# A change to a kernel

A Trainium2 kernel in Tile. Each change is traced through the code before it is run; then its result is given, and at the end why.

## The inputs

From the reference program:

~~~python
D_MODEL = 2048
BATCH = 1
SEQ = 256
DEPTH = 1
HEAD_DIM = 128
D_MIX = D_MODEL
POOL_WIDTH = D_MIX // 4
N_POOL_GROUPS = 4
POOL_GROUP_DIM = POOL_WIDTH // N_POOL_GROUPS
POOL_WINDOWS = (2, 4, 8, 16)
ATTN_WIDTH = D_MIX // 2
N_ATTN_HEADS = ATTN_WIDTH // HEAD_DIM
LRU_WIDTH = D_MIX - POOL_WIDTH - ATTN_WIDTH
N_LRU_BLOCKS = 4
LRU_BLOCK_DIM = LRU_WIDTH // N_LRU_BLOCKS
LRU_CONV_WIDTH = 4
LRU_C = 8.0
D_FF = ((8 * D_MODEL // 3 + 255) // 256) * 256
FFN_CONV_WIDTH = 3
Q_BLOCK = 128
N_IN = POOL_WIDTH + 3 * ATTN_WIDTH + N_ATTN_HEADS + 2 * LRU_WIDTH
EPS = 1e-6
DEPTH_2 = 2
CHUNK = 64
N_MEM = 256
N_BRANCH = 4
BRANCH_WIDTH = D_MODEL // 4
N_HEADS = BRANCH_WIDTH // HEAD_DIM
IDX_HEADS = 8
IDX_DIM = 64
TOPK_MAX = 256
ROPE_BASE = 10000.0
W = BRANCH_WIDTH
SPLIT_SIZES = (W, W, W, W, IDX_HEADS * IDX_DIM, IDX_DIM, IDX_HEADS,
               W, W, W, W,
               W, W, W, W,
               W, W,
               N_BRANCH * D_MODEL)
def setup_inputs(seed=0):
    out = dict(first_inputs(seed))
    for name, value in second_inputs(seed + 1).items():
        if name != "x":
            out[name + "_2"] = value
    return out
def setup_inputs(seed=0):
    import zlib
    import numpy as np
    out = dict(_drawn_inputs(seed))
    spreads = {}
    factors = {'lru_conv_b': 4.928,
     'lru_ba': 23.192,
     'lru_bi': 8.0,
     'ffn_conv_b': 7.256,
     'qk_norm_g_2': 8.0,
     'ret_norm_g_2': 5.935,
     'hgrn_norm_g_2': 5.833}
    for name, (base, spread) in spreads.items():
        noise = np.random.default_rng([zlib.crc32(name.encode()), seed]).standard_normal(out[name].shape)
        drawn = base * np.exp(spread * noise) if base else spread * noise
        out[name] = jnp.asarray(drawn.astype(out[name].dtype))
    for name, factor in factors.items():
        out[name] = (out[name] * factor).astype(out[name].dtype)
    return out
~~~

## The kernel

This version passes the check below. Parts that the changes do not touch are left out, as marked.

~~~python
import math
from contextlib import ExitStack
import numpy as np
import concourse.bass as bass
import concourse.tile as tile
from concourse import mybir
from concourse._compat import with_exitstack
F32 = mybir.dt.float32
F32R = mybir.dt.float32r
I32 = mybir.dt.int32
AF = mybir.ActivationFunctionType
ALU = mybir.AluOpType
AX = mybir.AxisListType
D = 2048
S = 256
EPS = 1e-6
NF = 44
HEADS = 4
QK = 128 ** -0.5
_COLS = [
    ("c", 16), ("g_mix", 16), ("g_ffn", 16), ("lam", 4), ("lcw", 16), ("lcb", 4), ("lba", 4), ("lbi", 4),
    ("psc", 4), ("fcw", 3 * NF), ("fcb", NF), ("bf", 8),
    ("ng", 32), ("qkg", 8), ("retg", 8), ("hgg", 8), ("lbl", 8), ("badac", 64),
]
_OFF = {}
_o = 0
for _n, _w in _COLS:
    _OFF[_n] = _o
    _o += _w
NCOLS = _o
CH_IN2 = ["cf", "cq", "ci", "cz", "aq", "ak", "av", "az", "qi", "bq", "bk", "bv", "bz", "mq", "mz"]
OFF_IN2 = {
    "aq": 0, "ak": 512, "av": 1024, "az": 1536, "qi": 2048, "bq": 2632, "bk": 3144, "bv": 3656, "bz": 4168,
    "cf": 4680, "ci": 5192, "cq": 5704, "cz": 6216, "mq": 6728, "mz": 7240,
}
NT4 = 30
NT2 = 5
LEVELS = [1, 2, 4, 8, 16, 32, 64]
@with_exitstack
def tile_body(ctx, tc, a, out, parts=("b1", "l0", "l1")):
    nc = tc.nc
    V, A, G, PE = nc.vector, nc.scalar, nc.gpsimd, nc.tensor
    const = ctx.enter_context(tc.tile_pool(name="const", bufs=1))
    big = ctx.enter_context(tc.tile_pool(name="big", bufs=NT4))
    raw_p = ctx.enter_context(tc.tile_pool(name="raw", bufs=3))
    wt_p = ctx.enter_context(tc.tile_pool(name="wt", bufs=3))
    t2_p = ctx.enter_context(tc.tile_pool(name="t2", bufs=NT2))
    sm_p = ctx.enter_context(tc.tile_pool(name="sm", bufs=24))
    ps_g = ctx.enter_context(tc.tile_pool(name="ps_g", bufs=4, space=bass.MemoryType.PSUM))
    ps_s = ctx.enter_context(tc.tile_pool(name="ps_s", bufs=4, space=bass.MemoryType.PSUM))
    def t4(shape, name, dt=F32):
        return big.tile([128] + list(shape), dt, tag="t4", name=name)
    def t2(shape, name, dt=F32):
        return t2_p.tile([128] + list(shape), dt, tag="t2", name=name)
    def sm(n, name):
        return sm_p.tile([128, n], F32, tag="sm", name=name)
    def pg(shape, name):
        return ps_g.tile([128] + list(shape), F32, tag="g", name=name)
    def pss(shape, name):
        return ps_s.tile([128] + list(shape), F32, tag="s", name=name)
    def mm(o, l, r, start, stop):
        PE.matmul(o, l, r, start=start, stop=stop, skip_group_check=True)
    cols = const.tile([128, NCOLS], F32, name="cols")
    kc = const.tile([128, 7 * 128], F32, name="kc")
    rope_c = const.tile([128, 2, 2, 128], F32, name="rope_c")
    nc.sync.dma_start(cols, a["cols"])
    nc.sync.dma_start(kc, a["kc"])
    def col(name, i=0, n=1):
        o = _OFF[name] + i
        return cols[:, o:o + n]
    ident = kc[:, 0:128]
    tri = kc[:, 128:256]
    ones = kc[:, 256:384]
    cmask = kc[:, 384:640]
    shift = kc[:, 640:896]
    half = const.tile([128, 8], F32, name="half")
    V.memset(half, -0.5)
    x = [const.tile([128, 2, 512], F32, name=f"x{i}") for i in range(4)]
    for i in range(4):
        nc.sync.dma_start(x[i], a["x"][i])
    nc.sync.dma_start(rope_c, a["rope"])
    P_DMA = 600
    P_SPLIT = 150
    def raw_load(src, shape):
        r = raw_p.tile([128] + list(shape), F32, tag="raw", name="raw")
        with tc.high_priority(offset=P_DMA):
            nc.sync.dma_start(r, src)
        return r
    def split(src, shape):
        h = wt_p.tile([128] + list(shape), F32R, tag="wh", name="wh")
        l = wt_p.tile([128] + list(shape), F32R, tag="wl", name="wl")
        with tc.high_priority(offset=P_SPLIT):
            A.activation(h, src, AF.Copy)
            V.tensor_tensor(l, src, h.bitcast(F32), ALU.subtract)
        return h, l
    def weights(src, nk):
        for g in range(0, nk, 4):
            r = raw_load(src[:, g:g + 4, :], [4, 512])
            for j in range(0, 4, 2):
                h, l = split(r[:, j:j + 2, :], [2, 512])
                for i in range(2):
                    yield g + j + i, h[:, i, :], l[:, i, :]
    def gemm_x(act, src, nk, name, step=None, w=512):
        ps = [pg([512], f"{name}{t}") for t in range(2)]
        for k, h, l in weights(src, nk):
            xh, xl = act(k)
            for t in range(2):
                ts = slice(t * 128, t * 128 + 128)
                mm(ps[t], xh[:, ts], h, k == 0, False)
                mm(ps[t], xh[:, ts], l, False, False)
                mm(ps[t], xl[:, ts], h, False, k == nk - 1)
            if step is not None and k % 4 == 3:
                step()
        return ps
    def gemm_w(act, src, nk, name, step=None):
        ps = [pg([2, 256], f"{name}{t}") for t in range(2)]
        for k, h, l in weights(src, nk):
            xh, xl = act(k)
            for b in range(4):
                o = ps[b // 2][:, b % 2, :]
                bs = slice(b * 128, b * 128 + 128)
                mm(o, h[:, bs], xh, k == 0 and b % 2 == 0, False)
                mm(o, l[:, bs], xh, False, False)
                mm(o, h[:, bs], xl, False, k == nk - 1)
            if step is not None and k % 4 == 3:
                step()
        return ps
    class Act:
        def __init__(self, n, name):
            self.hi = [None] * n
            self.lo = [None] * n
            self.name = name
        def alloc(self, i):
            if self.hi[i] is None:
                self.hi[i] = t4([4, 256], f"{self.name}h{i}", F32R)
                self.lo[i] = t4([4, 256], f"{self.name}l{i}", F32R)
        def __call__(self, k):
            return self.hi[k // 4][:, k % 4, :], self.lo[k // 4][:, k % 4, :]
        def parts(self, k, n):
            self.alloc(k // 4)
            s = slice(k % 4, k % 4 + n)
            return self.hi[k // 4][:, s, :], self.lo[k // 4][:, s, :]
    def act_from(dst, k, n, src, scale=None):
        h, l = dst.parts(k, n)
        if scale is None:
            A.activation(h, src, AF.Copy)
            V.tensor_tensor(l, src, h.bitcast(F32), ALU.subtract)
        else:
            A.activation(h, src, AF.Copy, scale=scale)
            V.scalar_tensor_tensor(l, src, scale, h.bitcast(F32), op0=ALU.mult, op1=ALU.subtract)
    def chunk_to_act(dst, c, xc, scale):
        for j in range(2):
            p = pss([2, 256], "tp")
            for i in range(2):
                f = (2 * j + i) * 128
                for t in range(2):
                    PE.transpose(p[:, i, t * 128:t * 128 + 128], xc[:, t, f:f + 128], ident)
            k = 4 * c + 2 * j
            s = scale(k)
            if isinstance(s, float):
                act_from(dst, k, 2, p, s)
            else:
                for i in range(2):
                    act_from(dst, k + i, 1, p[:, i:i + 1, :], scale(k + i))
    def rsqrt(dst, ss, n, mul, add):
        v = sm(n, "rsv")
        G.tensor_scalar(v, ss, mul, add, op0=ALU.mult, op1=ALU.add)
        G.tensor_tensor(dst, v, half[:, 0:n], ALU.pow)
    def sumsq_x(name):
        q = sm(8, name)
        for c in range(4):
            for t in range(2):
                z = t2([512], "sq")
                A.activation(z, x[c][:, t, :], AF.Square, accum_out=q[:, t * 4 + c:t * 4 + c + 1])
        r = sm(2, name + "r")
        V.tensor_reduce(r, q.rearrange("p (t c) -> p t c", t=2), axis=AX.X, op=ALU.add)
        return r
    def log1p_exp_neg_abs(dst, src, n):
        e = sm(n, "l1e")
        A.activation(e, src, AF.Abs)
        A.activation(e, e, AF.Exp, scale=-1.0)
        z = sm(n, "l1z")
        V.tensor_scalar(z, e, 2.0, None, op0=ALU.add)
        V.reciprocal(z, z)
        V.tensor_tensor(z, e, z, ALU.mult)
        q = sm(n, "l1q")
        V.tensor_tensor(q, z, z, ALU.mult)
        p = sm(n, "l1p")
        V.tensor_scalar(p, q, 1.0 / 17.0, None, op0=ALU.mult)
        for d in (15.0, 13.0, 11.0, 9.0, 7.0, 5.0, 3.0):
            V.scalar_tensor_tensor(p, p, 1.0 / d, q, op0=ALU.add, op1=ALU.mult)
        V.scalar_tensor_tensor(p, p, 1.0, z, op0=ALU.add, op1=ALU.mult)
        V.tensor_scalar(dst, p, 2.0, None, op0=ALU.mult)
    memkv = {}
    def spread(todo, groups):
        n, due = len(todo), [0.0]
        def step(rest=False):
            due[0] += n / groups
            while todo and (rest or due[0] >= 1.0):
                due[0] -= 1.0
                todo.pop(0)()
        return step
    def mem_layer(l, act, step=None, between=None):
        kp = gemm_x(act, a["w_mem"][l, 0], 16, "mk", step)
        mk = t4([2, 512], f"mk{l}")
        for t in range(2):
            A.activation(mk[:, t, :], kp[t], AF.Copy)
        kT = head_norm_T(mk, col("qkg", l * 4 + 3), f"mkT{l}")
        if between is not None:
            between()
        vp = gemm_x(act, a["w_mem"][l, 1], 16, "mv", step)
        mv = t4([2, 512], f"mv{l}")
        for t in range(2):
            A.activation(mv[:, t, :], vp[t], AF.Copy)
        memkv[l] = (kT, mv)
    def head_rstd(src, name, factor=1.0):
        ss = sm(8, name)
        for t in range(2):
            z = t2([512], "hsq")
            A.activation(z, src[t], AF.Square)
            V.tensor_reduce(ss[:, t * 4:t * 4 + 4], z.rearrange("p (h d) -> p h d", h=4), axis=AX.X, op=ALU.add)
        r = sm(8, name + "r")
        f2 = 1.0 / (factor * factor)
        rsqrt(r, ss, 8, f2 / 128.0, f2 * EPS)
        return r
    def bc_heads(r, t0, nt):
        return r[:, t0 * 4:(t0 + nt) * 4].unsqueeze(2).to_broadcast([128, nt * 4, 128])
    def heads_T(src, dst, g=None):
        for j in range(2):
            p = pss([2, 256], "hT")
            for i in range(2):
                h = 2 * j + i
                for t in range(2):
                    PE.transpose(p[:, i, t * 128:t * 128 + 128], src[:, t, h * 128:h * 128 + 128], ident)
            A.activation(dst[:, 2 * j:2 * j + 2, :], p, AF.Copy, scale=1.0 if g is None else g)
    def head_norm_T(src, g, name):
        r = head_rstd([src[:, t, :] for t in range(2)], name + "n")
        s8 = src.rearrange("p t (h d) -> p (t h) d", h=4)
        V.tensor_tensor(s8, s8, bc_heads(r, 0, 2), ALU.mult)
        dst = t4([4, 256], name)
        heads_T(src, dst, g)
        return dst
    def block1():
        cs = sm(16, "cs")
        A.activation(cs, col("c", 0, 16), AF.Tanh, scale=0.5)
        V.scalar_tensor_tensor(cs, cs, 1.0, col("c", 0, 16), op0=ALU.add, op1=ALU.mult)
        V.tensor_scalar(cs, cs, 0.5, None, op0=ALU.mult)
        csb = cs.unsqueeze(2).to_broadcast([128, 16, 128])
        accs = {}
        def ada_begin(s):
            accs[s] = [t4([1024], f"acc{s}_{i}") for i in range(2)]
        def ada_step(s, k):
            r = raw_load(a["w_ada"][k * 128:k * 128 + 128, s * D:s * D + D], [D])
            for i in range(2):
                w = r[:, i * 1024:i * 1024 + 1024]
                if k == 0:
                    V.tensor_scalar(accs[s][i], w, cs[:, 0:1], None, op0=ALU.mult)
                else:
                    V.scalar_tensor_tensor(accs[s][i], w, cs[:, k:k + 1], accs[s][i], op0=ALU.mult, op1=ALU.add)
        def ada_cols(s):
            o = sm(16, "adac")
            for b in range(0, 16, 4):
                p = pss([4, 128], "adap")
                for i in range(4):
                    f = (b + i) % 8 * 128
                    PE.transpose(p[:, i, :], accs[s][b // 8][:, f:f + 128], ident)
                V.tensor_reduce(o[:, b:b + 4], p, axis=AX.X, op=ALU.add)
            return o
        def bias_row(s, i):
            row = t2([512], "brow")
            o = (s == 5) * D + i * 512
            nc.scalar.dma_start(row, a["brows"][:, o:o + 512].to_broadcast([128, 512]))
            return row
        def ada_rows(s):
            t = [t4([2, 512], f"gt{s}_{i}") for i in range(2)]
            for i in range(4):
                p = pss([512], "adar")
                mm(p, ones, accs[s][i // 2][:, i % 2 * 512:i % 2 * 512 + 512], True, True)
                V.tensor_tensor(t[i // 2][:, i % 2, :], p, bias_row(s, i), ALU.add)
            return t
        gt1 = []
        gt1_p = [None]
        def gt1_step(n):
            i, g = divmod(n, 4)
            if n == 0:
                gt1.extend(t4([2, 512], f"gt2_{j}") for j in range(2))
            r = raw_load(a["w_gt1"][i][:, 4 * g:4 * g + 4, :], [4, 512])
            if g == 0:
                gt1_p[0] = pss([512], "gt1p")
            for k in range(4):
                mm(gt1_p[0], csb[:, 4 * g + k, :], r[:, k, :], g == 0 and k == 0, g == 3 and k == 3)
            if g == 3:
                V.tensor_tensor(gt1[i // 2][:, i % 2, :], gt1_p[0], bias_row(2, i), ALU.add)
        def mod_cols(g, s_sh, s_sc, name):
            order = (0, 1, 3, 4)
            gs = sm(16, name + "g")
            p = ada_cols(s_sc)
            V.scalar_tensor_tensor(gs, p, 1.0, col("badac", 16 * order.index(s_sc), 16), op0=ALU.add, op1=ALU.add)
            V.tensor_tensor(gs, gs, g, ALU.mult)
            sh = sm(16, name + "s")
            p = ada_cols(s_sh)
            V.tensor_tensor(sh, p, col("badac", 16 * order.index(s_sh), 16), ALU.add)
            return gs, sh
        mem = Act(4, "mem")
        for i in range(4):
            r = raw_load(a["memT"][:, 4 * i:4 * i + 4, :], [4, 256])
            act_from(mem, 4 * i, 4, r)
        ada_begin(1)
        ada_begin(0)
        step0 = spread([lambda s=s, k=k: ada_step(s, k) for k in range(16) for s in (1, 0)], 12)
        mem_layer(0, mem, step0)
        gsh = []
        def last_mem(step=None):
            if not gsh:
                step0(True)
                gsh.append(mod_cols(col("g_mix", 0, 16), 0, 1, "m1"))
        mem_layer(1, mem, step0, last_mem)
        del mem
        sp = sm(4, "sp")
        log1p_exp_neg_abs(sp, col("lam", 0, 4), 4)
        nl = sm(4, "nl")
        V.tensor_scalar(nl, col("lam", 0, 4), -1.0, 0.0, op0=ALU.mult, op1=ALU.max)
        V.tensor_tensor(sp, sp, nl, ALU.add)
        sp_a, sp_t = sm(4, "spa"), sm(4, "spt")
        V.tensor_scalar(sp_a, sp, -8.0, None, op0=ALU.mult)
        V.tensor_scalar(sp_t, sp, 8.0, None, op0=ALU.mult)
        nba, hbi = sm(4, "nba"), sm(4, "hbi")
        V.tensor_scalar(nba, col("lba", 0, 4), -1.0, None, op0=ALU.mult)
        V.tensor_scalar(hbi, col("lbi", 0, 4), 0.5, None, op0=ALU.mult)
        def modulated(gs, sh, name):
            ss = sumsq_x(name + "q")
            rs = sm(2, name + "r")
            rsqrt(rs, ss, 2, 1.0 / D, EPS)
            h = Act(4, name)
            for c in range(4):
                xn = t4([2, 512], "xn")
                for t in range(2):
                    A.activation(xn[:, t, :], x[c][:, t, :], AF.Copy, scale=rs[:, t:t + 1])
                for j in range(2):
                    p = pss([2, 256], "tp")
                    for i in range(2):
                        f = (2 * j + i) * 128
                        for t in range(2):
                            PE.transpose(p[:, i, t * 128:t * 128 + 128], xn[:, t, f:f + 128], ident)
                    k = 4 * c + 2 * j
                    tmp = t2([2, 256], "hm")
                    for i in range(2):
                        A.activation(tmp[:, i, :], p[:, i, :], AF.Identity, scale=gs[:, k + i:k + i + 1], bias=sh[:, k + i:k + i + 1])
                    act_from(h, k, 2, tmp)
            return h
        h = modulated(*gsh[0], "h1")
        ada_begin(4)
        ada_begin(3)
        step_gt1 = spread([lambda n=n: gt1_step(n) for n in range(16)], 34)
        step_mod = spread([lambda s=s, k=k: ada_step(s, k) for k in range(16) for s in (4, 3)], 48)
        def step1():
            step_gt1()
            step_mod()
        y = Act(4, "y")
        lx = t4([4, 256], "lx")
        p = gemm_w(h, a["win1"][0], 16, "lx", step1)
        for j in range(2):
            A.activation(lx[:, 2 * j:2 * j + 2, :], p[j], AF.Copy)
        xc = t4([4, 256], "xc")
        for b in range(4):
            A.activation(xc[:, b, :], lx[:, b, :], AF.Identity, scale=col("lcw", 12 + b), bias=col("lcb", b))
            for n in (1, 2, 3):
                V.scalar_tensor_tensor(xc[:, b, n:], lx[:, b, 0:256 - n], col("lcw", 4 * (3 - n) + b), xc[:, b, n:],
                                       op0=ALU.mult, op1=ALU.add)
        lw = t4([8, 128], "lw")
        nc.scalar.dma_start(lw, a["lruw"])
        gr = t4([4, 256], "gr")
        gi = t4([4, 256], "gi")
        for w, (dst, bias, f, s) in enumerate(((gr, nba, AF.Exp, -1.0), (gi, hbi, AF.Tanh, 0.5))):
            for j in range(2):
                p = pss([2, 256], "lg")
                for i in range(2):
                    b = 2 * j + i
                    mm(p[:, i, :], lw[:, w * 4 + b, :], xc[:, b, :], True, True)
                for i in range(2):
                    b = 2 * j + i
                    A.activation(dst[:, b, :], p[:, i, :], f, scale=s, bias=bias[:, b:b + 1])
        V.tensor_scalar(gr, gr, 1.0, None, op0=ALU.add)
        V.reciprocal(gr, gr)
        la = t4([4, 256], "la")
        lt = t4([4, 256], "lt")
        for b in range(4):
            A.activation(la[:, b, :], gr[:, b, :], AF.Exp, scale=sp_a[:, b:b + 1])
            A.activation(lt[:, b, :], gr[:, b, :], AF.Tanh, scale=sp_t[:, b:b + 1])
        u = gr
        V.tensor_tensor(u, la, la, ALU.mult)
        V.scalar_tensor_tensor(u, u, 1.0, lt, op0=ALU.add, op1=ALU.mult)
        A.activation(u, u, AF.Sqrt, scale=0.25)
        V.scalar_tensor_tensor(gi, gi, 1.0, xc, op0=ALU.add, op1=ALU.mult)
        V.tensor_tensor(u, u, gi, ALU.mult)
        hs = gi
        for b in range(4):
            V.tensor_tensor_scan(hs[:, b, :], la[:, b, :], u[:, b, :], 0.0, op0=ALU.mult, op1=ALU.add)
        p = gemm_w(h, a["win1"][1], 16, "ly", step1)
        ly = lx
        yq = lt
        for j in range(2):
            A.activation(ly[:, 2 * j:2 * j + 2, :], p[j], AF.Copy)
        A.activation(yq, ly, AF.Square)
        V.tensor_scalar(yq, yq, 0.044715, 1.0, op0=ALU.mult, op1=ALU.add)
        V.tensor_tensor(yq, yq, ly, ALU.mult)
        A.activation(yq, yq, AF.Tanh, scale=math.sqrt(2.0 / math.pi))
        V.scalar_tensor_tensor(yq, yq, 1.0, ly, op0=ALU.add, op1=ALU.mult)
        V.tensor_tensor(yq, yq, hs, ALU.mult)
        act_from(y, 12, 4, yq, 0.5)
        qT = [t4([4, 256], f"qT{i}") for i in range(2)]
        kT = [t4([4, 256], f"kT{i}") for i in range(2)]
        for i in range(2):
            p = gemm_w(h, a["win1"][2 + i], 16, "q", step1)
            for j in range(2):
                A.activation(qT[i][:, 2 * j:2 * j + 2, :], p[j], AF.Copy, scale=QK)
        for i in range(2):
            p = gemm_w(h, a["win1"][4 + i], 16, "k", step1)
            for j in range(2):
                A.activation(kT[i][:, 2 * j:2 * j + 2, :], p[j], AF.Copy)
        zf = forget_logits(h)
        lf = sm(16, "lf")
        fx = sm(16, "fx")
        V.tensor_tensor(fx.rearrange("p (t h) -> p t h", t=2), zf[:, :, 0:8],
                        col("bf", 0, 8).unsqueeze(1).to_broadcast([128, 2, 8]), ALU.add)
        log1p_exp_neg_abs(lf, fx, 16)
        V.scalar_tensor_tensor(lf, fx, 0.0, lf, op0=ALU.min, op1=ALU.subtract)
        p = pss([16], "F")
        mm(p[:, 0:8], tri, lf[:, 0:8], True, True)
        mm(p[:, 8:16], ones, lf[:, 0:8], True, False)
        mm(p[:, 8:16], tri, lf[:, 8:16], False, True)
        Fc = sm(16, "Fc")
        V.tensor_copy(Fc, p)
        p = pss([256], "FT")
        for t in range(2):
            PE.transpose(p[0:8, t * 128:t * 128 + 128], Fc[:, t * 8:t * 8 + 8], ident)
        nFT = t2([256], "nFT")
        G.memset(nFT, 0.0)
        A.activation(nFT[0:8, :], p[0:8, :], AF.Copy, scale=-1.0)
        sel = t4([8, 128], "sel")
        nc.scalar.dma_start(sel, a["sel"])
        p = gemm_w(h, a["win1"][6], 16, "pool", step1)
        up = t4([4, 256], "up")
        for j in range(2):
            A.activation(up[:, 2 * j:2 * j + 2, :], p[j], AF.Copy)
        pw = t4([8, 128], "pw")
        nc.scalar.dma_start(pw[:, 0:4, :], a["poolw"])
        rc = t4([4, 256], "rc")
        nc.scalar.dma_start(rc, a["poolrc"])
        pa = t4([4, 256], "pa")
        pb = t4([4, 256], "pb")
        src, dst = up, pa
        for g in range(4):
            n = 1 << g
            V.tensor_copy(dst[:, g:, 0:n], src[:, g:, 0:n])
            V.tensor_tensor(dst[:, g:, n:], src[:, g:, n:], src[:, g:, 0:256 - n], ALU.add)
            V.tensor_tensor(rc[:, g, :], rc[:, g, :], dst[:, g, :], ALU.mult)
            src, dst = dst, (pb if dst is pa else pa)
        V.tensor_tensor(rc, rc, up, ALU.subtract)
        for j in range(2):
            p = pss([2, 256], "py")
            for i in range(2):
                g = 2 * j + i
                mm(p[:, i, :], pw[:, g, :], rc[:, g, :], True, True)
            for i in range(2):
                act_from(y, 2 * j + i, 1, p[:, i:i + 1, :], col("psc", 2 * j + i))
        v = [t4([2, 512], f"v{i}") for i in range(2)]
        def values(i):
            p = gemm_x(h, a["win1"][7 + i], 16, "v", step1)
            for t in range(2):
                A.activation(v[i][:, t, :], p[t], AF.Copy)
        PT = {}
        def scores(hd):
            i, j = divmod(hd, 4)
            q_, k_ = qT[i][:, j, :], kT[i][:, j, :]
            p = pss([384], "sc")
            mm(p[:, 0:128], q_[:, 0:128], k_[:, 0:128], True, False)
            mm(p[:, 0:128], sel[:, hd, :], nFT[:, 0:128], False, True)
            mm(p[:, 128:384], q_[:, 128:256], k_, True, False)
            mm(p[:, 128:384], sel[:, hd, :], nFT, False, True)
            s_ = t2([384], "fs")
            V.scalar_tensor_tensor(s_[:, 0:128], p[:, 0:128], Fc[:, hd:hd + 1], cmask[:, 128:256], op0=ALU.add, op1=ALU.add)
            V.scalar_tensor_tensor(s_[:, 128:384], p[:, 128:384], Fc[:, 8 + hd:9 + hd], cmask, op0=ALU.add, op1=ALU.add)
            m_ = sm(4, "fm")
            V.tensor_reduce(m_[:, 0:1], s_[:, 0:128], axis=AX.X, op=ALU.max, negate=True)
            V.tensor_reduce(m_[:, 1:2], s_[:, 128:384], axis=AX.X, op=ALU.max, negate=True)
            A.activation(s_[:, 0:128], s_[:, 0:128], AF.Exp, bias=m_[:, 0:1], accum_out=m_[:, 2:3])
            A.activation(s_[:, 128:384], s_[:, 128:384], AF.Exp, bias=m_[:, 1:2], accum_out=m_[:, 3:4])
            V.reciprocal(m_[:, 2:4], m_[:, 2:4])
            G.tensor_scalar(s_[:, 0:128], s_[:, 0:128], m_[:, 2:3], None, op0=ALU.mult)
            G.tensor_scalar(s_[:, 128:384], s_[:, 128:384], m_[:, 3:4], None, op0=ALU.mult)
            p = pss([384], "pt")
            PE.transpose(p[:, 0:128], s_[:, 0:128], ident)
            PE.transpose(p[:, 128:256], s_[:, 128:256], ident)
            PE.transpose(p[:, 256:384], s_[:, 256:384], ident)
            t_ = t2([384], "PT")
            A.activation(t_, p, AF.Copy)
            PT[hd] = t_
        def pv(hp):
            p = pss([2, 256], "pv")
            for i in range(2):
                hd = 2 * hp + i
                vi, vj = divmod(hd, 4)
                vv = v[vi][:, :, vj * 128:vj * 128 + 128]
                mm(p[:, i, :], vv[:, 0, :], PT[hd][:, 0:256], True, False)
                mm(p[:, i, 128:256], vv[:, 1, :], PT[hd][:, 256:384], False, True)
            act_from(y, 4 + 2 * hp, 2, p)
        for i in range(2):
            values(i)
            for hp in range(2):
                for j in range(2):
                    scores(4 * i + 2 * hp + j)
                pv(2 * i + hp)
        step_gt1(True)
        del h
        gt = gt1
        for c in range(4):
            p = gemm_x(y, a["wo1"][c], 16, "wo", step_mod)
            for t in range(2):
                z = t2([512], "wz")
                V.tensor_tensor(z, p[t], gt[c // 2][:, c % 2, :], ALU.mult)
                V.tensor_tensor(x[c][:, t, :], x[c][:, t, :], z, ALU.add)
        step_mod(True)
        h = modulated(*mod_cols(col("g_ffn", 0, 16), 3, 4, "m2"), "h2")
        ada_begin(5)
        step2 = spread([lambda k=k: ada_step(5, k) for k in range(16)], 46)
        halves = [range(0, 12), range(12, 22)]
        for hf, pairs in enumerate(halves):
            gT = Act(6, f"gT{hf}")
            for n, c in enumerate(pairs):
                p = gemm_w(h, a["wgu"][c], 16, "gu", step2)
                ga = t2([2, 256], "ga")
                gt_ = t2([2, 256], "gt_")
                for i in range(2):
                    j = 2 * c + i
                    g_ = p[i][:, 0, :]
                    A.activation(ga[:, i, :], g_, AF.Identity, scale=col("fcw", 2 * NF + j), bias=col("fcb", j))
                    V.scalar_tensor_tensor(ga[:, i, 1:], g_[:, 0:255], col("fcw", NF + j), ga[:, i, 1:], op0=ALU.mult, op1=ALU.add)
                    V.scalar_tensor_tensor(ga[:, i, 2:], g_[:, 0:254], col("fcw", j), ga[:, i, 2:], op0=ALU.mult, op1=ALU.add)
                A.activation(gt_, ga, AF.Tanh, scale=0.5)
                V.scalar_tensor_tensor(ga, gt_, 1.0, ga, op0=ALU.add, op1=ALU.mult)
                for i in range(2):
                    V.tensor_tensor(ga[:, i, :], ga[:, i, :], p[i][:, 1, :], ALU.mult)
                act_from(gT, 2 * n, 2, ga, 0.5)
            nk = 2 * len(pairs)
            if hf == 0:
                step2(True)
                gt2 = ada_rows(5)
            for c in range(4):
                p = gemm_x(gT, a["wdn"][c][:, 24 * hf:24 * hf + nk, :], nk, "dn")
                for t in range(2):
                    z = t2([512], "wz")
                    V.tensor_tensor(z, p[t], gt2[c // 2][:, c % 2, :], ALU.mult)
                    V.tensor_tensor(x[c][:, t, :], x[c][:, t, :], z, ALU.add)
    def forget_logits(act):
        r = sm_p.tile([128, 128], F32, tag="swr", name="swr", bufs=1)
        nc.scalar.dma_start(r, a["wf1"])
        wh = sm_p.tile([128, 128], F32R, tag="swh", name="swh", bufs=1)
        wl = sm_p.tile([128, 128], F32R, tag="swl", name="swl", bufs=1)
# ... lines 560 to 562 left out
        for k in range(16):
# ... lines 564 to 567 left out
            mm(p[0:8, :], wh[:, ks], xl, False, k == 15)
        z = t2([256], "zfs")
        G.memset(z, 0.0)
        A.activation(z[0:8, :], p[0:8, :], AF.Copy)
# ... lines 572 to 575 left out
    lbA = const.tile([128, 8], F32, name="lbA")
    lbB = const.tile([128, 8], F32, name="lbB")
# ... lines 578 to 595 left out
    def layer_entry(l, first):
        h = Act(4, f"h{l}x")
        rr = const.tile([128, 2], F32, name=f"rr{l}")
        rh = const.tile([128, 2], F32, name=f"rh{l}")
        if first:
# ... lines 601 to 605 left out
            for c in range(4):
                for t in range(2):
                    z = t2([512], "sq")
                    A.activation(z, x[c][:, t, :], AF.Square, accum_out=q1[:, t * 4 + c:t * 4 + c + 1])
                    V.tensor_tensor(x[c][:, t, :], x[c][:, t, :], fg[c // 2][:, c % 2, :], ALU.mult)
                    z = t2([512], "sq")
                    A.activation(z, x[c][:, t, :], AF.Square, accum_out=q2[:, t * 4 + c:t * 4 + c + 1])
                chunk_to_act(h, c, x[c], lambda k: col("ng", l * 16 + k))
            s1, s2, r1 = sm(2, "s1"), sm(2, "s2"), sm(2, "r1")
            V.tensor_reduce(s1, q1.rearrange("p (t c) -> p t c", t=2), axis=AX.X, op=ALU.add)
# ... lines 616 to 621 left out
            for c in range(4):
                for t in range(2):
                    V.tensor_scalar(x[c][:, t, :], x[c][:, t, :], r1[:, t:t + 1], None, op0=ALU.mult)
        else:
            q1 = sm(8, "q1")
            for c in range(4):
                for t in range(2):
                    z = t2([512], "sq")
                    A.activation(z, x[c][:, t, :], AF.Square, accum_out=q1[:, t * 4 + c:t * 4 + c + 1])
                chunk_to_act(h, c, x[c], lambda k: col("ng", l * 16 + k))
            s1 = sm(2, "s1")
            V.tensor_reduce(s1, q1.rearrange("p (t c) -> p t c", t=2), axis=AX.X, op=ALU.add)
            rsqrt(rr, s1, 2, 1.0 / D, EPS)
        V.tensor_scalar(rh, rr, 0.5, None, op0=ALU.mult)
        return h, rr, rh
    def layer(l, h, rr, rh):
        rb = t2([2, 128], "rb")
        for t in range(2):
            V.tensor_copy(rb[:, t, :], rr[:, t:t + 1].to_broadcast([128, 128]))
# ... lines 641 to 643 left out
        rrow = sm_p.tile([128, 256], F32, tag="rrow", name="rrow", bufs=1)
        A.activation(rrow, p, AF.Copy)
        rrow2 = rrow.unsqueeze(1).to_broadcast([128, 2, 256])
        def src(name):
            return a["win2"][l, CH_IN2.index(name)]
        def in_x(name):
            p = gemm_x(h, src(name), 16, name)
            o = t4([2, 512], f"{name}{l}")
            for t in range(2):
                A.activation(o[:, t, :], p[t], AF.Copy, scale=rr[:, t:t + 1])
            return o
        def in_silu(name):
            p = gemm_x(h, src(name), 16, name)
            o = t4([2, 512], f"{name}{l}")
            for t in range(2):
                z = t2([512], "zt")
                A.activation(z, p[t], AF.Tanh, scale=rh[:, t:t + 1])
                A.activation(o[:, t, :], p[t], AF.Copy, scale=rr[:, t:t + 1])
                V.scalar_tensor_tensor(o[:, t, :], z, 1.0, o[:, t, :], op0=ALU.add, op1=ALU.mult)
            return o
        def in_w(name):
            p = gemm_w(h, src(name), 16, name)
            o = t4([4, 256], f"{name}{l}")
            for j in range(2):
                V.tensor_tensor(o[:, 2 * j:2 * j + 2, :], p[j], rrow2, ALU.mult)
            return o
        def to_branch(br, g=None):
            b = Act(1, f"br{l}")
            for j in range(2):
# ... lines 673 to 677 left out
                if g is None:
                    act_from(b, 2 * j, 2, p)
                else:
                    for i in range(2):
                        act_from(b, 2 * j + i, 1, p[:, i:i + 1, :], g(2 * j + i))
            return b
        def normed_branch(o, sz, g):
            r = head_rstd(o, f"nb{l}", factor=0.5)
            br = t4([2, 512], f"nbr{l}")
            for t in range(2):
                V.tensor_tensor(br[:, t, :], o[t], sz[:, t, :], ALU.mult)
            b8 = br.rearrange("p t (h d) -> p (t h) d", h=4)
            V.tensor_tensor(b8, b8, bc_heads(r, 0, 2), ALU.mult)
            return to_branch(br, g)
        def softmax_pv(scores, v, sz, nk):
            br = t4([2, 512], f"sbr{l}")
            for t in range(2):
# ... lines 695 to 697 left out
                for j in range(2):
                    s_ = scores(t, j)
                    V.tensor_reduce(su[:, 2 * j:2 * j + 2], s_, axis=AX.X, op=ALU.max, negate=True)
                    e = t2([2, n * 128], "ex")
                    for i in range(2):
                        hd = 2 * j + i
# ... lines 704 to 720 left out
        def mix_c():
# ... lines 722 to 733 left out
            AT = t4([2, 4, 128], "AT")
# ... lines 735 to 741 left out
            for n, b in enumerate(LEVELS):
                V.tensor_tensor(qt, q, f, ALU.mult)
                if b == 1:
                    kk_ = kin
                else:
                    V.tensor_tensor(kt, kin, Gs, ALU.mult)
                    kk_ = kt
# ... lines 749 to 762 left out
            for hd in range(4):
                mm(p[:, hd, :], kt[:, hd, 0:128], qt[:, hd, 128:256], True, True)
            Ax = t2([4, 128], "AX")
            A.activation(Ax, p, AF.Copy)
            ci = in_x("ci")
            sz = in_silu("cz")
            o = [pss([512], "co") for _ in range(2)]
            for t in range(2):
                for hd in range(4):
                    hs_ = slice(hd * 128, hd * 128 + 128)
                    mm(o[t][:, hs_], AT[:, t, hd, :], ci[:, t, hs_], True, t == 0)
                    if t == 1:
                        mm(o[t][:, hs_], Ax[:, hd, :], ci[:, 0, hs_], False, True)
            return normed_branch(o, sz, lambda hd: col("hgg", l * 4 + hd))
        def mix_a():
            kp = pss([256], "ki")
            for g in range(2):
                r = raw_load(a["wki2"][l][:, g * 8:g * 8 + 8, :], [8, 128])
                for j in range(2):
                    wh, wl = split(r[:, 4 * j:4 * j + 4, :], [4, 128])
                    for i in range(4):
# ... lines 784 to 787 left out
                        mm(kp, wh[:, i, :], xl, False, k == 15)
            kw = t2([256], "kw")
            V.tensor_tensor(kw, kp, rrow, ALU.mult)
            p = pss([2, 128], "wiT")
# ... lines 792 to 796 left out
            for i in range(2):
                mm(p[:, i, :], shift[:, i * 128:i * 128 + 128], kw, True, True)
            ki = t2([2, 256], "ki")
            A.activation(ki, p, AF.Copy)
            qi = in_w("qi")
            score = [t2([256], f"score{t}") for t in range(2)]
            for t in range(2):
                n = 128 * (t + 1)
                for j in range(2):
                    for b in range(2):
                        p = pss([2, n], "ix")
                        for i in range(2):
                            mm(p[:, i, :], qi[:, 2 * j + b, t * 128:t * 128 + 128], ki[:, i, 0:n], True, True)
                        z = t2([2, n], "ixr")
                        A.activation(z, p, AF.Relu, scale=0.125)
                        for i in range(2):
                            hd = 4 * j + 2 * b + i
                            w_ = ws[:, t * 8 + hd:t * 8 + hd + 1]
                            if hd == 0:
                                V.tensor_scalar(score[t][:, 0:n], z[:, i, :], w_, None, op0=ALU.mult)
                            else:
                                V.scalar_tensor_tensor(score[t][:, 0:n], z[:, i, :], w_, score[t][:, 0:n], op0=ALU.mult, op1=ALU.add)
                V.memset(score[t][0:64, n - 64:n], -3.0e38)
# ... lines 820 to 832 left out
            def scores(t, j):
                n = 128 * (t + 1)
                p = pss([2, n], "as")
                for i in range(2):
                    mm(p[:, i, :], qT[:, 2 * j + i, t * 128:t * 128 + 128], kT[:, 2 * j + i, 0:n], True, True)
                s_ = t2([2, n], "asm")
                V.tensor_tensor(s_, p, score[t][:, 0:n].unsqueeze(1).to_broadcast([128, 2, n]), ALU.add)
                return s_
            return softmax_pv(scores, av, sz, lambda t: t + 1)
        def mix_b():
            def roped(name, kn):
# ... lines 844 to 859 left out
            dec0 = t4([4, 256], "dec0")
            dec1 = t2([4, 128], "dec1")
            nc.scalar.dma_start(dec0, a["dec0"])
            nc.scalar.dma_start(dec1, a["dec1"])
# ... lines 864 to 877 left out
            for t in range(2):
                for hd in range(4):
                    hs_ = slice(hd * 128, hd * 128 + 128)
                    mm(o[t][:, hs_], s0[:, hd, t * 128:t * 128 + 128], bv[:, 0, hs_], True, t == 0)
                    if t == 1:
                        mm(o[t][:, hs_], s1[:, hd, :], bv[:, 1, hs_], False, True)
            return normed_branch(o, sz, lambda hd: col("retg", l * 4 + hd))
        def mix_m():
            kT, mv = memkv[l]
# ... lines 887 to 891 left out
            def scores(t, j):
                p = pss([2, 256], "ms")
                for i in range(2):
                    mm(p[:, i, :], qT[:, 2 * j + i, t * 128:t * 128 + 128], kT[:, 2 * j + i, :], True, True)
                return p
            return softmax_pv(scores, mv, sz, lambda t: 2)
        merged = [None] * 4
        def gates(n, c):
            p = gemm_x(h, a["wgate2"][l, n, c], 16, "gate")
            sg = t4([2, 512], f"sg{l}")
            for t in range(2):
                A.activation(sg[:, t, :], p[t], AF.Tanh, scale=rh[:, t:t + 1])
            return sg
        def prod(n, c, sg, br, first):
            p = gemm_x(br, a["wbr2"][l, n, c], 4, "prod")
            if first:
                merged[c] = t4([2, 512], f"mg{l}")
            for t in range(2):
                if first:
                    V.scalar_tensor_tensor(merged[c][:, t, :], sg[:, t, :], 1.0, p[t], op0=ALU.add, op1=ALU.mult)
                else:
                    z = t2([512], "pz")
                    V.scalar_tensor_tensor(z, sg[:, t, :], 1.0, p[t], op0=ALU.add, op1=ALU.mult)
                    G.tensor_tensor(merged[c][:, t, :], merged[c][:, t, :], z, ALU.add)
        mixes = [(2, mix_c), (0, mix_a), (1, mix_b), (3, mix_m)]
        br = mixes[0][1]()
        for m, (n, _) in enumerate(mixes):
            nxt = mixes[m + 1][1]() if m + 1 < 4 else None
            sgs = [gates(n, c) for c in range(4)]
            for c in range(4):
# ... lines 922 to 924 left out
        for c in range(4):
            chunk_to_act(mT, c, merged[c], lambda k: 0.5)
        for c in range(4):
            p = gemm_x(mT, a["wo2"][l, c], 16, "wo2")
            for t in range(2):
                V.tensor_tensor(x[c][:, t, :], x[c][:, t, :], p[t], ALU.add)
    if "b1" in parts:
        block1()
    else:
        mem = Act(4, "mem")
        for i in range(4):
# ... lines 936 to 943 left out
    for l in range(2):
        if f"l{l}" in parts:
            h, rr, rh = layer_entry(l, l == 0 and "nofg" not in parts)
            layer(l, h, rr, rh)
    for c in range(4):
        nc.sync.dma_start(out.rearrange("o (t p) d -> p (o t) d", p=128)[:, :, c * 512:c * 512 + 512], x[c])
def _pack(w, n=512):
    k, m = w.shape
    return np.ascontiguousarray(w.reshape(k // 128, 128, m // n, n).transpose(2, 1, 0, 3))
def _colmat(v):
    return v.reshape(-1, 128).T
def prepare(i):
# ... lines 956 to 973 left out
    a["kc"] = np.concatenate([
        (s == t).astype(f32), (s <= t).astype(f32), np.ones((128, 128), f32),
        np.zeros((128, 128), f32), np.where(t <= s, 0.0, -1e30).astype(f32),
        ((s == t) & (s < 64)).astype(f32), (s + 64 == t).astype(f32),
# ... lines 978 to 1022 left out
def kernel(**inputs):
# ... lines 1024 to 1029 left out
    for name, v in prepare(inputs).items():
        arrays[f"in_{name}_dram"] = v
        args[name] = nc.dram_tensor(f"in_{name}_dram", v.shape, _mybir.dt.from_np(v.dtype), kind="ExternalInput").ap()
    out = nc.dram_tensor("out_0_dram", (1, S, D), F32, kind="ExternalOutput").ap()
# ... lines 1034 to 1038 left out
~~~

## The check

Each version is built for the chip and then run in the instruction-level simulator with its race detector on. The run must end, and the outputs must be finite and agree with the reference within bounds. A version can fail by a data race, a semaphore race, a deadlock, NaN or inf, wrong values, a read of memory that it has not written, or a refusal by the build. The simulator fills memory that was never written with NaN and refuses most reads of bytes that still belong to an earlier tile. Tile gives a tile its slot at its first write; tiles of one tag take their slots in the order in which the code first writes them, while other ready work may be reordered; a deadlock over slots is found when the kernel is built.

## Change 1, to the kernel above

~~~diff
--- before.py
+++ after.py
@@ -33,8 +33,14 @@
     "aq": 0, "ak": 512, "av": 1024, "az": 1536, "qi": 2048, "bq": 2632, "bk": 3144, "bv": 3656, "bz": 4168,
     "cf": 4680, "ci": 5192, "cq": 5704, "cz": 6216, "mq": 6728, "mz": 7240,
 }
-NT4 = 30
+NT4 = 24
 NT2 = 5
+NRAW = 3
+NWT = 6
+GT1_PE = (0,)
+P_DMA = 600
+P_SPLIT = 150
+FILL = (34, 48)
 LEVELS = [1, 2, 4, 8, 16, 32, 64]
 @with_exitstack
 def tile_body(ctx, tc, a, out, parts=("b1", "l0", "l1")):
@@ -42,8 +48,8 @@
     V, A, G, PE = nc.vector, nc.scalar, nc.gpsimd, nc.tensor
     const = ctx.enter_context(tc.tile_pool(name="const", bufs=1))
     big = ctx.enter_context(tc.tile_pool(name="big", bufs=NT4))
-    raw_p = ctx.enter_context(tc.tile_pool(name="raw", bufs=3))
-    wt_p = ctx.enter_context(tc.tile_pool(name="wt", bufs=3))
+    raw_p = ctx.enter_context(tc.tile_pool(name="raw", bufs=NRAW))
+    wt_p = ctx.enter_context(tc.tile_pool(name="wt", bufs=NWT))
     t2_p = ctx.enter_context(tc.tile_pool(name="t2", bufs=NT2))
     sm_p = ctx.enter_context(tc.tile_pool(name="sm", bufs=24))
     ps_g = ctx.enter_context(tc.tile_pool(name="ps_g", bufs=4, space=bass.MemoryType.PSUM))
@@ -79,8 +85,6 @@
     for i in range(4):
         nc.sync.dma_start(x[i], a["x"][i])
     nc.sync.dma_start(rope_c, a["rope"])
-    P_DMA = 600
-    P_SPLIT = 150
     def raw_load(src, shape):
         r = raw_p.tile([128] + list(shape), F32, tag="raw", name="raw")
         with tc.high_priority(offset=P_DMA):
@@ -279,18 +283,29 @@
                 V.tensor_tensor(t[i // 2][:, i % 2, :], p, bias_row(s, i), ALU.add)
             return t
         gt1 = []
-        gt1_p = [None]
+        gt1_a = [None, None]
         def gt1_step(n):
             i, g = divmod(n, 4)
             if n == 0:
                 gt1.extend(t4([2, 512], f"gt2_{j}") for j in range(2))
             r = raw_load(a["w_gt1"][i][:, 4 * g:4 * g + 4, :], [4, 512])
+            on_pe = i in GT1_PE
             if g == 0:
-                gt1_p[0] = pss([512], "gt1p")
+                gt1_a[0] = pss([512], "gt1p") if on_pe else t2([512], "gt1a")
             for k in range(4):
-                mm(gt1_p[0], csb[:, 4 * g + k, :], r[:, k, :], g == 0 and k == 0, g == 3 and k == 3)
+                kk = 4 * g + k
+                if on_pe:
+                    mm(gt1_a[0], csb[:, kk, :], r[:, k, :], kk == 0, kk == 15)
+                elif kk == 0:
+                    V.tensor_scalar(gt1_a[0], r[:, k, :], cs[:, 0:1], None, op0=ALU.mult)
+                else:
+                    V.scalar_tensor_tensor(gt1_a[0], r[:, k, :], cs[:, kk:kk + 1], gt1_a[0], op0=ALU.mult, op1=ALU.add)
             if g == 3:
-                V.tensor_tensor(gt1[i // 2][:, i % 2, :], gt1_p[0], bias_row(2, i), ALU.add)
+                p = gt1_a[0]
+                if not on_pe:
+                    p = pss([512], "gt1p")
+                    mm(p, ones, gt1_a[0], True, True)
+                V.tensor_tensor(gt1[i // 2][:, i % 2, :], p, bias_row(2, i), ALU.add)
         def mod_cols(g, s_sh, s_sc, name):
             order = (0, 1, 3, 4)
             gs = sm(16, name + "g")
@@ -351,8 +366,8 @@
         h = modulated(*gsh[0], "h1")
         ada_begin(4)
         ada_begin(3)
-        step_gt1 = spread([lambda n=n: gt1_step(n) for n in range(16)], 34)
-        step_mod = spread([lambda s=s, k=k: ada_step(s, k) for k in range(16) for s in (4, 3)], 48)
+        step_gt1 = spread([lambda n=n: gt1_step(n) for n in range(16)], FILL[0])
+        step_mod = spread([lambda s=s, k=k: ada_step(s, k) for k in range(16) for s in (4, 3)], FILL[1])
         def step1():
             step_gt1()
             step_mod()
~~~

### Trace

1. The diff, hunk by hunk.
 - Constants: `NT4` 30 to 24 (slots of tag "t4"), `NRAW = 3`, `NWT = 6`, `GT1_PE = (0,)`, `P_DMA`, `P_SPLIT`, `FILL`.
 - Pools: `raw` keeps 3 slots; `wt` (tags "wh", "wl") goes from 3 to 6.
 - `P_DMA` and `P_SPLIT` move to module level with the same values.
 - `gt1_step`: strip i = 0 stays on the tensor engine in a "gt1p" PSUM tile. Strips 1 to 3 accumulate on Vector in a "t2" tile, which a `ones` matmul then sums into a late "gt1p" tile.
 - `spread` takes 34 and 48 from `FILL`.

2. Space. A "t4" tile is 4*256*4 = 4096 bytes per partition, so 6 fewer slots free 24576 bytes. A "wh" or "wl" tile is 2*512*4 = 4096 bytes, so 3 more slots on each of two tags take 24576 bytes. The sum is unchanged, so no space refusal arises from this.

3. Moved names. `raw_load` and `split` read `P_DMA` and `P_SPLIT` at call time and now find them at module level, still 600 and 150. `FILL[0]` and `FILL[1]` equal the old literals, so the filler pace is the same.

4. Arithmetic of the new path. The old path summed cs[p,kk]*r[p,k,col] over kk and p through `csb`, giving the same row on every output partition. The new path sums over kk on Vector: `tensor_scalar` at kk = 0, then `scalar_tensor_tensor` for 1 to 15. Then `mm(p, ones, gt1_a[0], True, True)` sums over p. The value is the same up to rounding. The operands are fp32 in SBUF, the output is 512 fp32, one bank, and `[128,1]` scalars from `cs` are legal on Vector. `cs` is written before any step.

5. Does the in-place accumulator race? Each `scalar_tensor_tensor` reads what the previous one wrote on the same engine. The Trainium skill warns that the drain alone does not make such a read safe, but here Tile tracks the read-after-write on that tile and generates the wait. Closed by that tracking.

6. Can the long-lived "gt1a" starve tag "t2", with 5 slots? `step_gt1` gains 16/34 = 0.47 per call. Strip 3 (n = 12 to 15) runs about calls 26 to 34, so it is open during the first `scores`. The peak there in code order is `nFT`, "gt1a", PT of the first head, and "fs" or PT of the second head: 4. That fits. "brow" comes at g = 3 inside a gemm, when "fs" is already dead. No cycle shows here.

7. PSUM tag "s", 4 slots: strip 0 holds one as before, and strips 1 to 3 hold one only briefly. This is lighter than before.

8. Now "t4" at 24 slots. Which tiles must be live together in `block1`, counting from first write to last access? Early: `mem` 8, `accs[1]` and `accs[0]` 4, growing to `memkv` 4 plus `mk` 1, gives 17 at most. It fits.

9. LRU stretch. After `modulated`: `h` 8, `memkv` 4 (read only in `layer`, by `kT, mv = memkv[l]`), `accs[4]` and `accs[3]` 4. That is 16. `gt2_0` is first written at n = 3, about call 9, and so not yet. `lx`, `xc`, `gr`, `gi`, `la`, `lt` bring 22, with `lw` already dead. It fits.

10. After `act_from(y, 12, 4, ...)`: `h` 8, `memkv` 4, accumulators 4, y[3] hi and lo 2 = 18. `qT` 2 and `kT` 2 make 22. `gt2_0` is written during the q gemms at call 9: 23. `sel` is loaded before the pool gemm: 24. All slots are taken. `forget_logits` is partly left out; nothing printed in it uses "t4", and any such tile would only raise the count.

11. Pool gemm, calls 25 to 28. Twelve pops need 12*34/16 = 25.5, so call 26 runs n = 11 and first writes `gt2_1` in `V.tensor_tensor(gt1[i // 2]...)`: tile 25. Then follow `up` 26, `pw` 27, `rc` 28, `pa` 29 and `pb` 30. `pw` is read by the "py" matmuls, and `rc` and `up` by the window loop, whose first trip writes `pa` and second `pb`. The count reaches exactly 30, the old `NT4`, which agrees with the passing version.

12. Can any of the 24 holders end before tile 25 is written?
 - `memkv`: read in the later layers, no.
 - `accs[4]`, `accs[3]`: last read in `mod_cols` after the wo gemms, which come later in every tag's order.
 - y[3]: last read by `gemm_x(y, a["wo1"][c], ...)`.
 - `gt2_0`: read after those gemms.
 - `qT`, `kT`, `sel`: last read in `scores(7)`. Its "sc" tile of tag "s" comes after the "py" tiles, whose matmuls need `pw` and `rc`, tiles 27 and 28.
 - `h`: last read in `values(1)`. Tag "g" has 4 slots; the pool gemm takes 2, drained only into `up` (26), and `values(0)` takes 2, drained only into `v`, later still. So `values(1)` gets no bank.
 Every release waits on a tile that itself waits for a release.

13. Does reordering open a way out? Tiles of one tag are first written in code order, so `v` or y tiles cannot jump ahead of tile 25, and nothing but a release can supply a slot. Even if `gt2_1` were counted elsewhere, the pool stage needs 30 live tiles against 24. The cycle holds on every schedule.

14. Weighing. The Vector path for strips 1 to 3, the t2 pressure and the wider weight pool all close. The cut to 24 "t4" slots does not: the pool stretch of `block1` needs 30 at once. The forecast is a slot deadlock, expected when the kernel is built, before any value is computed.

Verdict before the run: it deadlocks (chance of passing: 3 in 100).

### Result

The version deadlocked.

~~~text
DeadlockException: Deadlock detected!
Tile gt2_1_1267 (needed by I-2948, InstTensorTensor from kernel.py::308) is waiting for a slot of tag 't4' of pool 'big' (bufs=24); all of that tag's slots are held by acc3_0_1083, acc3_1_1084, acc4_0_1081, acc4_1_1082, gt2_0_1266, h1h0_992, h1h1_1017, h1h2_1042, h1h3_1067, h1l0_993, h1l1_1018, h1l2_1043, h1l3_1068, kT0_1673, kT1_1674, mkT0_322, mkT1_713, mv0_517, mv1_923, qT0_1671, qT1_1672, sel_2814, yh3_1667, yl3_1668.
Tile v0_3388 (needed by I-3396, InstMatmult from kernel.py::68) is waiting for a slot of tag 'g' of pool 'ps_g' (bufs=4); all of that tag's slots are held by pool0_2816, pool1_2817, v0_3120, v1_3121.
Tile wh_3513 (needed by I-3515, InstActivation from kernel.py::97) is waiting for a slot of tag 'wh' (without tag= or offset=, a tile's tag is its name) of pool 'wt' (bufs=6); all of that tag's slots are held by wh_3392, wh_3408, wh_3426, wh_3442, wh_3464, wh_3480.
Tile raw_3725 (needed by I-3726, InstDMACopy from kernel.py::91) is waiting for a slot of tag 'raw' (without tag= or offset=, a tile's tag is its name) of pool 'raw' (bufs=3); all of that tag's slots are held by raw_3511, raw_3653, raw_3691.
If the tiles on a line above must be live at the same time, raise bufs= for their tag or give some of them another tag.
  line 1049, in kernel: with _tile.TileContext(nc) as tc:
~~~

## Trying a fix

Steps 10 to 13 found it: `gt2_1`, tile 25, finds 24 `t4` holders named, and the pool stretch needs 30. `NT4` must return to 30; its 24576 bytes were spent on `NWT`, so the two lines go back together. The Vector strips stay.

~~~diff
--- before.py
+++ after.py
@@ -34,8 +34,8 @@
     "cf": 4680, "ci": 5192, "cq": 5704, "cz": 6216, "mq": 6728, "mz": 7240,
 }
-NT4 = 24
+NT4 = 30
 NT2 = 5
 NRAW = 3
-NWT = 6
+NWT = 3
 GT1_PE = (0,)
 P_DMA = 600
~~~

Thirty `t4` slots meet the pool stretch exactly, and pv(0) also reaches 30 with `y[1]`. The space total is the passing version's. The new risk is `t2`: in code order `nFT`, `gt1a` and two `PT` take four of the five slots, and the left-out part of `forget_logits` overlaps strip 2. The first-write order otherwise leaves no cycle, and the Vector sums differ only by rounding, so a pass is likely. Chance of passing: 92 in 100.

The patched version passed the check.

The run confirms that `NT4` 30 with `NWT` 3 cures the fault in the simulator, and that the Vector strips fit five `t2` slots; the patched version was not run on a chip. It gives up the whole wider weight pool. "the pool stretch needs 30" and "`NT4` must return to 30" are false: that is the count in code order, and by the printed code 26 slots already break this wait. No run shows another place to mend.

## Why change 1 failed

The deciding rule comes from the check's text: tiles of one tag are first written in code order. The near release is `h`, whose last readers are the `values(1)` matmuls. They need two "g" tiles, and the pool gemm's pair is read only into `up`, which comes after `gt2_1` in the tag's order. The other pair belongs to `values(0)` and is read only into `v[0]`, later still.

So slots for `gt2_1` and `up`, 26 in all, open the wait. The pool banks then drain, `values(1)` can finish, and the eight slots of `h` serve `pw`, `rc`, `pa`, `pb`, y[0] hi and lo and `v[0]`, with one left over. In code order, with `h` held to its last reader, the stretch counts 30.

The original `NT4 = 30` had six slots more than 24 and four more than this wait needs, which protected these lines. With 30 slots the tiles that code order holds at once all have a slot in this stretch, whatever is released early.

On a chip. The build stops while the instructions are being ordered, so no program exists and nothing reaches a chip.

The trace in hindsight. The forecast was right. Step 12 decided it: its two links, no slot for `gt2_1` and no bank for `values(1)`, match the message's first two lines, and step 10 lists the 24 holders.

Step 13, "the pool stage needs 30 live tiles against 24", and step 14, "needs 30 at once", are false as minimums: `h` can be released once `up` is written, so 26 slots open this wait. Step 11's 30 is the count with `h` still held, so its agreement with the old `NT4` does not show that 30 are required. The patched version has 30 and does not test a smaller number.

Step 6 puts strip 3 at "about calls 26 to 34"; n = 12 needs 13 * 34/16 = 27.6, so it starts at call 28. Step 12 says that `qT` and `kT` are last read in `scores(7)`; that holds for `qT[1]` and `kT[1]`, while `qT[0]` and `kT[0]` are last read in `scores(3)`. That also comes after the "py" tiles, so the conclusion stands.

Step 10 noted that `forget_logits` is partly left out; the holder list shows no tile of it.

To carry over. When `bufs` of a shared tag is cut, list the holders at each first write and follow each possible release through the other pools it needs. A given wait opens at the count at which a release becomes reachable that serves the tiles next in order, and this can be below the total counted in code order. The pool as a whole needs enough slots for every such wait.
